# A change to a kernel

A Trainium2 kernel in Tile. Each change is traced through the code before it is run; then its result is given, and at the end why.

## The inputs

From the reference program:

~~~python
D_MODEL = 1024
BATCH = 1
SEQ = 1024
DEPTH = 1
DEC_BATCH = 1
DEC_SEQ = 64
PAST_LEN = 128
CHUNK = 64
RET_HEADS = 8
RET_DK = 64
RET_DV = 64
RET_QK = RET_HEADS * RET_DK
RET_WIDTH = RET_HEADS * RET_DV
RET_THETA = 10000.0
DIFF_HEADS = 4
DIFF_DK = 64
DIFF_DV = 2 * DIFF_DK
DIFF_QK = DIFF_HEADS * 2 * DIFF_DK
DIFF_WIDTH = DIFF_HEADS * DIFF_DV
ROPE_THETA = 500000.0
ROPE_DIM = DIFF_DK // 4
MIX_WIDTH = RET_WIDTH + DIFF_WIDTH
Q_BLOCK = 128
EPS = 1e-6
NEG_BIG = -1e30
IN_SIZES = (RET_QK, RET_QK, RET_WIDTH, RET_WIDTH, DIFF_QK, DIFF_QK, DIFF_WIDTH, DIFF_WIDTH)
IN_SPLITS = tuple(sum(IN_SIZES[:i + 1]) for i in range(len(IN_SIZES) - 1))
IN_WIDTH = sum(IN_SIZES)
kernel_name = 'hybrid_retention_diffattn_stream_step'
_first_inputs = setup_inputs
_narrow_inputs = setup_inputs
_drawn_inputs = setup_inputs
def setup_inputs(seed: int = 0) -> dict:
    key = jax.random.key(seed)
    ks = jax.random.split(key, 15)
    f32 = jnp.float32
    nrm = jax.random.normal
    return {
        'x_prompt': nrm(ks[0], (BATCH, SEQ, D_MODEL), f32),
        'x_sample': nrm(ks[1], (DEC_BATCH, DEC_SEQ, D_MODEL), f32),
        'cache_k': nrm(ks[2], (DEPTH, DEC_BATCH, PAST_LEN, DIFF_HEADS, DIFF_DV), f32),
        'cache_v': nrm(ks[3], (DEPTH, DEC_BATCH, PAST_LEN, DIFF_HEADS, DIFF_DV), f32),
        'state_ret': nrm(ks[4], (DEPTH, DEC_BATCH, RET_HEADS, RET_DK, RET_DV), f32),
        'norm_g': 1.0 + 0.02 * nrm(ks[5], (DEPTH, D_MODEL), f32),
        'w_in': nrm(ks[6], (DEPTH, D_MODEL, IN_WIDTH), f32) * (D_MODEL ** -0.5),
        'w_out': nrm(ks[7], (DEPTH, MIX_WIDTH, D_MODEL), f32) * (MIX_WIDTH ** -0.5),
        'ret_norm_g': 1.0 + 0.02 * nrm(ks[8], (DEPTH, RET_WIDTH), f32),
        'diff_norm_g': 1.0 + 0.02 * nrm(ks[9], (DEPTH, DIFF_DV), f32),
        'lam_q1': 0.1 * nrm(ks[10], (DEPTH, DIFF_DK), f32),
        'lam_k1': 0.1 * nrm(ks[11], (DEPTH, DIFF_DK), f32),
        'lam_q2': 0.1 * nrm(ks[12], (DEPTH, DIFF_DK), f32),
        'lam_k2': 0.1 * nrm(ks[13], (DEPTH, DIFF_DK), f32),
        'final_norm_g': 1.0 + 0.02 * nrm(ks[14], (D_MODEL,), f32),
    }
def setup_inputs(seed=0):
    import zlib
    import numpy as np
    out = dict(_first_inputs(seed))
    spreads = {}
    factors = {}
    for name, (base, spread) in spreads.items():
        noise = np.random.default_rng([zlib.crc32(name.encode()), seed]).standard_normal(out[name].shape)
        drawn = base * np.exp(spread * noise) if base else spread * noise
        out[name] = __import__('jax').numpy.asarray(drawn.astype(out[name].dtype))
    for name, factor in factors.items():
        out[name] = (out[name] * factor).astype(out[name].dtype)
    return out
def setup_inputs(seed=0):
    out = dict(_narrow_inputs(seed))
    wider = {'ret_norm_g': 8.85, 'diff_norm_g': 9.56, 'lam_q1': 12.0, 'final_norm_g': 3.23}
    for name, times in wider.items():
        mean = out[name].mean()
        out[name] = (mean + times * (out[name] - mean)).astype(out[name].dtype)
    return out
def setup_inputs(seed=0):
    import zlib
    import numpy as np
    out = dict(_drawn_inputs(seed))
    spreads = {}
    factors = {}
    for name, (base, spread) in spreads.items():
        noise = np.random.default_rng([zlib.crc32(name.encode()), seed]).standard_normal(out[name].shape)
        drawn = base * np.exp(spread * noise) if base else spread * noise
        out[name] = __import__('jax').numpy.asarray(drawn.astype(out[name].dtype))
    for name, factor in factors.items():
        out[name] = (out[name] * factor).astype(out[name].dtype)
    return out
~~~

## The kernel

This version passes the check below.

~~~python
import math
from contextlib import ExitStack
import numpy as np
import concourse.bass as bass
import concourse.tile as tile
from concourse import mybir
from concourse.masks import make_identity
from concourse._compat import with_exitstack
F32 = mybir.dt.float32
F32R = mybir.dt.float32r
AF = mybir.ActivationFunctionType
ALU = mybir.AluOpType
AX = mybir.AxisListType
PSUM = bass.MemoryType.PSUM
DRAM = bass.MemoryType.DRAM
D = 1024
SEQ = 1024
NS = 64
PAST = 128
NT = SEQ // 128
KD = D // 128
EPS = 1e-6
NEG_BIG = -1e30
LAMBDA_INIT = 0.8 - 0.6 * math.exp(-0.3 * 0)
RET_H = 8
DIFF_H = 4
WRING = 12
D_QK = 3500
D_SPLIT = 4600
D_SC = 2400
D_SOFT = 3500
D_SOFT2 = 7500
D_WT = 2200
D_WT2 = 1000
D_NORM = 4000
R_QK = 4500
R_T = 1900
R_AT = 1900
R_NORM = 4500
MIXA = 3
X8 = 4000
PACE = 7000
PACE_I = 1500
PACE_L = 1000
HOLD = {
    (0, 0, 1): 1658, (0, 0, 2): 1288, (0, 0, 3): 1174, (0, 1, 1): 1578, (0, 1, 2): 1158, (0, 1, 3): 1121,
    (0, 2, 1): 2079, (0, 2, 2): 1950, (0, 3, 1): 1764, (0, 3, 2): 1421, (0, 3, 3): 544, (0, 4, 1): 514,
    (0, 4, 2): 1440, (0, 4, 3): 1733, (0, 5, 2): 3393, (0, 5, 3): 584, (0, 6, 2): 4013, (0, 6, 3): 701,
    (0, 7, 1): 636, (0, 7, 2): 2262, (0, 8, 1): 279, (0, 8, 2): 685, (1, 0, 0): 290, (1, 1, 0): 826,
    (1, 1, 3): 437, (1, 2, 3): 888, (1, 3, 3): 511, (1, 5, 7): 653, (1, 6, 4): 511, (1, 7, 4): 935, (1, 8, 1): 805,
    (2, 0, 2): 495, (2, 1, 1): 478, (2, 2, 1): 398, (2, 2, 2): 698, (2, 3, 0): 259, (2, 3, 3): 386,
    (2, 4, 1): 1094, (2, 4, 2): 267, (2, 5, 1): 1015, (2, 7, 2): 535, (3, 0, 3): 412, (3, 1, 3): 1152,
    (3, 1, 5): 329, (3, 2, 3): 3488, (3, 2, 4): 478, (3, 3, 3): 1731, (3, 3, 4): 1235, (3, 4, 4): 798,
    (3, 5, 1): 887, (3, 6, 4): 511, (3, 7, 2): 1457, (3, 7, 4): 934, (3, 8, 4): 607, (4, 0, 2): 495,
    (4, 1, 1): 344, (4, 1, 3): 429, (4, 2, 1): 800, (4, 2, 2): 698, (4, 3, 2): 278, (4, 3, 3): 1793,
    (4, 4, 0): 1001, (4, 4, 1): 579, (4, 4, 2): 540, (4, 5, 3): 322, (4, 6, 2): 931, (4, 7, 1): 327,
    (4, 7, 2): 1613, (5, 0, 0): 439, (5, 0, 3): 447, (5, 1, 3): 689, (5, 1, 5): 812, (5, 2, 3): 684,
    (5, 6, 4): 1007, (5, 7, 2): 2143, (5, 7, 4): 649, (6, 0, 2): 495, (6, 1, 1): 344, (6, 1, 3): 429,
    (6, 2, 1): 800, (6, 2, 2): 698, (6, 3, 1): 627, (6, 3, 3): 694, (6, 4, 0): 706, (6, 4, 1): 760, (7, 0, 3): 734,
    (7, 1, 3): 398, (7, 2, 3): 878, (7, 2, 5): 1198, (7, 3, 3): 2172, (7, 3, 5): 385, (7, 4, 2): 1268,
    (7, 4, 4): 1986, (7, 5, 4): 3049, (7, 5, 6): 1548, (7, 6, 1): 1496, (7, 6, 3): 463, (7, 6, 4): 1190,
    (7, 6, 5): 650, (7, 6, 6): 371, (7, 6, 7): 888, (7, 7, 1): 872, (7, 7, 3): 402, (7, 7, 4): 268,
    (7, 7, 7): 3433, (7, 8, 4): 5546, (7, 8, 5): 849,
}
WARM = 24
POST0 = 6
HP, HM = 0, 0
WARM2, WARMK = 0, 2
WRAW = 3
PB = 3
QB = 5
GD = 7
GR = 2
SPACE = 0
SPACE0 = 4000
M_BUFS = 5
N0 = 4
WS_0 = 5
WS_D = 2
WS_R = 1
GORDER = [("R", 0), ("D", 0), ("R", 1), ("D", 1), ("R", 2), ("D", 2), ("R", 3), ("D", 3)]
@with_exitstack
def body(ctx, tc, I, O):
    nc = tc.nc
    pe, act, dve, pool = nc.tensor, nc.scalar, nc.vector, nc.gpsimd
    ctx.enter_context(tc.manual_schedule(engines={mybir.EngineType.PE}))
    class clk:
        t = 0.0
    def mm(out, lhsT, rhs, start, stop):
        n = 1
        for d in rhs.shape[1:]:
            n *= d
        clk.t += max(n, 256) / 2.37 if rhs.dtype == F32R else max(4 * n / 2.35, 214)
        pe.matmul(out, lhsT, rhs, start=start, stop=stop)
    def tr(out, in_):
        clk.t += 109
        pe.transpose(out, in_, ident)
    cp = ctx.enter_context(tc.tile_pool(name="cp", bufs=1))
    xp = ctx.enter_context(tc.tile_pool(name="xp", bufs=1))
    wp = ctx.enter_context(tc.tile_pool(name="wp", bufs=1))
    sp = ctx.enter_context(tc.tile_pool(name="sp", bufs=2))
    ps = ctx.enter_context(tc.tile_pool(name="ps", bufs=2, space=PSUM))
    dp = ctx.enter_context(tc.tile_pool(name="dp", bufs=1, space=DRAM))
    raw_w = {}
    def load_w(g, kk, parts=1):
        r = wp.tile([128, 2, 512], F32, tag="wraw", name=f"wr{g}_{kk}", bufs=WRAW)
        src = I["wg"][g, :, 2 * kk:2 * kk + 2] if g < 8 else I["wo"][g - 8, :, 2 * kk:2 * kk + 2]
        for p in range(parts):
            sl = slice(2 * p // parts, 2 * (p + 1) // parts)
            nc.sync.dma_start(r[:, sl], src[:, sl])
        raw_w[g, kk] = r
    wsp = {}
    def split_w_hi(g, k, eng=act):
        s = wp.tile([128, 2, 512], F32R, tag="wsp", name=f"ws{g}_{k}", bufs=WRING)
        w = raw_w[g, k // 2][:, k % 2, :]
        gain = (ng if g < 8 else og)[:, k:k + 1]
        if eng is act:
            act.activation(s[:, 0, :], w, AF.Copy, scale=gain)
        else:
            dve.tensor_scalar(s[:, 0, :], w, gain, None, ALU.mult)
        wsp[g, k] = s
    def split_w_lo(g, k):
        s = wsp[g, k]
        w, hi = raw_w[g, k // 2][:, k % 2, :], s[:, 0, :].bitcast(F32)
        gain = (ng if g < 8 else og)[:, k:k + 1]
        dve.scalar_tensor_tensor(s[:, 1, :], w, gain, hi, ALU.mult, ALU.subtract)
    def split_w(g, k):
        split_w_hi(g, k)
        split_w_lo(g, k)
    rstd = cp.tile([128, 9], F32, name="rstd")
    rstdh = cp.tile([128, 9], F32, name="rstdh")
    ssx = cp.tile([128, 9], F32, name="ssx")
    m05 = cp.tile([128, 9], F32, name="m05")
    pool.memset(m05, -0.5)
    early = cp.tile([128, 16], F32, name="early")
    nc.scalar.dma_start(early, I["early"])
    ng, og = early[:, 0:8], early[:, 8:16]
    dtab = cp.tile([128, 288], F32, name="dtab")
    dcs = dtab.rearrange("p (t a d) -> p t a d", t=9, a=2)
    wz = sp.tile([128, 256], mybir.dt.bfloat16, tag="mx", name="wz", bufs=2)
    pool.memset(wz, 0.0)
    wps = ps.tile([128, 512], F32, tag="o", name="wps", bufs=6 - M_BUFS)
    def warm(n):
        for _ in range(n):
            pe.matmul(wps[:, 0:256], wz[:, 0:128], wz, start=True, stop=True)
    warm(WARM)
    act.activation(rstd, m05, AF.Exp)
    pool.memset(rstd[64:128, 8:9], 0.0)
    pool.memset(rstdh[64:128, 8:9], 0.0)
    def rsq(out, ss, inv_n, n, rows):
        dve.tensor_scalar(out, ss, inv_n, EPS, ALU.mult, ALU.add)
        pool.tensor_tensor(out, out, m05[:rows, :n], ALU.pow)
    def split_x(hi, lo, xt):
        act.activation(hi, xt, AF.Copy)
        dve.tensor_tensor(lo, xt, hi.bitcast(F32), ALU.subtract)
    xh = xp.tile([128, 9, KD, 128], F32R, name="xh")
    xl = xp.tile([128, 8, KD, 128], F32R, name="xl")
    def x_hilo(i):
        if i < 8:
            return xh[:, i], xl[:, i]
        return xh[:, 8, :, 0:NS], xh[:, 8, :, NS:128]
    xraw = {}
    def load_x(i, half):
        n = 128 if i < 8 else NS
        ks = slice(4 * half, 4 * half + 4)
        xt = xp.tile([128, 4, 128], F32, tag="xraw", name=f"xraw{i}_{half}", bufs=2)
        nc.sync.dma_start(xt[:, :, :n], I["xtp"][i - N0][:, ks] if i < 8 else I["xts"][:, ks])
        xraw[i, half] = xt[:, :, :n]
    def prep_x(i, half):
        hi, lo = x_hilo(i)
        ks = slice(4 * half, 4 * half + 4)
        xt = xraw.pop((i, half))
        split_x(hi[:, ks], lo[:, ks], xt)
    xtok = {}
    def load_ss(i):
        rows = 128 if i < 8 else NS
        xtok[i] = wp.tile([128, D], F32, tag="wraw", name=f"xk{i}", bufs=WRAW)
        nc.sync.dma_start(xtok[i][:rows], I["xp"][128 * i:128 * i + 128] if i < 8 else I["xs"])
    def prep_ss(i):
        rows = 128 if i < 8 else NS
        xk = xtok.pop(i)
        act.activation(xk[:rows], xk[:rows], AF.Square, accum_out=ssx[:rows, i:i + 1])
        rsq(rstd[:rows, i:i + 1], ssx[:rows, i:i + 1], 1.0 / D, 1, rows)
        pool.tensor_scalar(rstdh[:rows, i:i + 1], rstd[:rows, i:i + 1], 0.5, None, ALU.mult)
    for k in range(KD):
        xt = xp.tile([128, N0, 128], F32, tag="xraw", name=f"x0_{k}", bufs=2)
        nc.sync.dma_start(xt, I["x0"][:, k])
        if k % 2 == 0:
            load_w(0, k // 2, 2)
        split_w_hi(0, k)
        split_x(xh[:, 0:N0, k], xl[:, 0:N0, k], xt)
        split_w_lo(0, k)
    ident = cp.tile([128, 128], F32, name="ident")
    make_identity(nc, ident)
    late = cp.tile([128, 1144], F32, name="late")
    load_ss(0)
    nc.sync.dma_start(late, I["late"])
    for half in range(2):
        load_x(N0, half)
    for i in range(1, N0):
        load_ss(i)
    rcs = late[:, 0:864].rearrange("p (t a d) -> p t a d", t=9, a=3)
    dec = late[:, 864:880].rearrange("p (a b) -> p a b", a=4)
    gam = late[:, 880:888].rearrange("p (a b) -> p a b", a=2)
    bmask, caus = late[:, 888:1016], late[:, 1016:1144]
    lamv = sp.tile([128, 4, 64], F32, tag="rqk", name="lamv", bufs=2)
    nc.sync.dma_start(lamv, I["lamv"])
    nc.sync.dma_start(dtab, I["dtab"])
    for j, (kind, _) in enumerate(GORDER):
        if kind == "D":
            pool.tensor_scalar(og[:, j:j + 1], og[:, j:j + 1], 1.0 - LAMBDA_INIT, None, ALU.mult)
    lp = sp.tile([128, 2, 64], F32, tag="mx", name="lp", bufs=2)
    ls = cp.tile([128, 2], F32, name="ls")
    nlam = cp.tile([128, 1], F32, name="nlam")
    lv = lamv.rearrange("p (a b) d -> p a b d", a=2)
    pool.tensor_tensor(lp, lv[:, :, 0, :], lv[:, :, 1, :], ALU.mult)
    dve.tensor_reduce(ls, lp, AX.X, ALU.add)
    act.activation(ls, ls, AF.Exp)
    pool.tensor_tensor(nlam, ls[:, 1:2], ls[:, 0:1], ALU.subtract)
    pool.tensor_scalar(nlam, nlam, -LAMBDA_INIT, None, ALU.add)
    qpads, turn = [], [0]
    for b in range(2):
        t = cp.tile([128, 2, 128], F32, name=f"qpad{b}")
        pool.memset(t, 0.0)
        qpads.append(t)
    S = [cp.tile([128, 128], F32, name=f"S{b}") for b in range(2)]
    mixd = dp.tile([7, 128, SEQ + NS], F32, name="mixd")
    yd = dp.tile([9, 128, 512], F32, name="yd")
    state = {}
    done = set()
    def proj(g, tiles):
        zz = {}
        for i in tiles:
            t = ztag(g, i)
            zz[i] = ps.tile([128, 512], F32, tag=t, name=f"z{g}_{i}", bufs=M_BUFS if t == "m" else 2)
        for k in range(KD):
            w = wsp[g, k]
            if g == 0 and tiles[0] == 0 and 1 <= k <= WARMK:
                warm(WARM2)
            for i in tiles:
                seq = [(xh, 0), (xl, 0), (xh, 1)] if i < 8 else [(xh, 0), (xh, 1)]
                for n, (xx, wi) in enumerate(seq):
                    mm(zz[i], xx[:, i, k], w[:, wi, :], start=(k == 0 and n == 0),
                       stop=(k == KD - 1 and n == len(seq) - 1))
                if i == 8 and k < 4:
                    split_w(g + 1, k + 4)
            if k < KD - 1:
                yield
        for i in tiles:
            z = zz[i]
            if i == 8:
                z = xp.tile([128, 512], F32, tag="xraw", name=f"zs{g}", bufs=2)
                act.activation(z[64:128], zz[i][64:128, :], AF.Copy)
                dve.tensor_tensor(z[0:64], z[64:128], zz[i][0:64, :], ALU.add)
            state[g, i] = z
    def gate_of(z, i, name, tag):
        th = sp.tile([128, 128], F32, tag="th", name=f"th{name}", bufs=1)
        gt = sp.tile([128, 128], F32, tag=tag, name=f"gt{name}", bufs=free0[tag])
        act.activation(th, z[:, 384:512], AF.Tanh, scale=rstdh[:, i:i + 1])
        dve.scalar_tensor_tensor(gt, th, 1.0, z[:, 384:512], ALU.add, ALU.mult)
        return gt
    mixbuf = {}
    vbuf = {}
    KHH, KLL = {}, {}
    def mix_out(g, i, mx, rows):
        tp = ps.tile([128, 512], F32, tag="m", name=f"mt{g}_{i}", bufs=M_BUFS)
        tr(tp[:, 0:128], mx)
        c, off = i // 2, 128 * (i % 2)
        if off == 0:
            mixbuf[g, c] = sp.tile([128, 256], F32, tag="mixT", name=f"mix{g}_{c}", bufs=5)
        with tc.high_priority(HM):
            act.activation(mixbuf[g, c][:, off:off + rows], tp[:, :rows], AF.Copy)
        done.add((g, i))
        rel("mx")
        if g < 7 and (i == 8 or i % 2 == 1):
            nc.sync.dma_start(mixd[g][:, 256 * c:256 * c + off + rows], mixbuf[g, c][:, :off + rows])
    def diff_post(g, h, i):
        z = state.pop((g, i))
        rows = 128 if i < 8 else NS
        r = rstd[:, i:i + 1]
        nm = f"{g}_{i}"
        if i == 0:
            vbuf[h] = sp.tile([128, NT, 128], F32, tag="vb", name=f"v{h}", bufs=1)
            KHH[h] = sp.tile([128, 2, SEQ], F32R, tag="khh", name=f"khh{h}", bufs=1)
            KLL[h] = sp.tile([128, 2, SEQ], F32R, tag="kll", name=f"kll{h}", bufs=1)
        if i < 8:
            vd = vbuf[h][:, i]
        else:
            vs = sp.tile([128, 128], F32, tag="vs", name=f"vs{h}", bufs=1)
            vd = vs
            cv = sp.tile([128, 128], F32, tag="cv", name=f"cv{h}", bufs=1)
            nc.sync.dma_start(cv, I["cv"][h])
        qk = sp.tile([128, 4, 64], F32, tag="qk", name=f"qk{nm}", bufs=QB)
        q = qk
        act.activation(q, z[:, 0:256].rearrange("p (c d) -> p c d", c=4), AF.Copy, scale=r)
        act.activation(vd, z[:, 256:384], AF.Copy, scale=r)
        gt = gate_of(z, i, nm, "gd")
        ta = sp.tile([128, 2, 4, 16], F32, tag="ta", name=f"ta{nm}", bufs=2)
        src = q[:, :, 0:16]
        C = dcs[:, i, 0].unsqueeze(1).to_broadcast([128, 4, 16])
        Sn = dcs[:, i, 1].unsqueeze(1).to_broadcast([128, 4, 16])
        dve.tensor_tensor(ta[:, 0], src, C, ALU.mult)
        for half in range(2):
            dve.tensor_tensor(ta[:, 1, :, 8 * half:8 * half + 8], q[:, :, 8 - 8 * half:16 - 8 * half],
                              Sn[:, :, 8 * half:8 * half + 8], ALU.mult)
        dve.tensor_tensor(src, ta[:, 0], ta[:, 1], ALU.add)
        nc.sync.dma_start(O["k"][h, :, i] if i < 8 else O["ks"][h], qk[:rows, 2:4].rearrange("p a b -> p (a b)"))
        if i == 7:
            nc.sync.dma_start(O["v"][h], vbuf[h])
        if i == 8:
            nc.sync.dma_start(O["vs"][h], vs[:rows])
        yield D_QK + (X8 if i == 8 else 0), dict(qs=1)
        T = ps.tile([128, 2, 128], F32, tag="m", name=f"T{nm}", bufs=M_BUFS)
        for c in range(2):
            tr(T[:, c, :], qk[:, 2 * c:2 * c + 2].rearrange("p a b -> p (a b)"))
        rel("q")
        qs = sp.tile([128, 2, 128], F32R, tag="qs", name=f"qs{nm}", bufs=2)
        khh, kll = KHH[h], KLL[h]
        o0, nk = (128 * i, 128 * (i + 1)) if i < 8 else (PAST, PAST + NS)
        if i == 8:
            ck = sp.tile([128, 2, PAST], F32, tag="rta", name=f"ck{h}", bufs=1)
            nc.sync.dma_start(ck, I["ck"][h])
            act.activation(khh[:, :, 0:PAST], ck, AF.Copy)
            dve.tensor_tensor(kll[:, :, 0:PAST], ck, khh[:, :, 0:PAST].bitcast(F32), ALU.subtract)
        for c in range(2):
            own, oth = slice(64 * c, 64 * c + 64), slice(64 - 64 * c, 128 - 64 * c)
            act.activation(qs[own, c], T[own, 0], AF.Copy, scale=0.125)
            dve.scalar_tensor_tensor(qs[oth, c], T[own, 0], 0.125, qs[own, c].bitcast(F32), ALU.mult, ALU.subtract)
            kc = khh[:, c, o0:o0 + rows]
            act.activation(kc[own], T[own, 1, :rows], AF.Copy)
            act.activation(kc[oth], T[own, 1, :rows], AF.Copy)
            for half in (own, oth):
                dve.tensor_tensor(kll[half, c, o0:o0 + rows], T[own, 1, :rows], kc[own].bitcast(F32), ALU.subtract)
        yield D_SPLIT, dict(p=2)
        blocks = [(128 * j, min(128, nk - 128 * j)) for j in range((nk + 127) // 128)]
        per = len(blocks) if len(blocks) <= 4 else (len(blocks) + 1) // 2
        segs = [blocks[b:b + per] for b in range(0, len(blocks), per)]
        ns = len(segs)
        P = []
        zz = sp.tile([128, 2, 2], F32, tag="zz", name=f"zz{nm}", bufs=2)
        nm_ = sp.tile([128, 2, 2], F32, tag="nm", name=f"nm{nm}", bufs=2)
        for c in range(2):
            p = sp.tile([128, 1024], F32, tag="p", name=f"p{nm}_{c}", bufs=PB)
            P.append(p)
            if i == 8 and c == 0:
                pool.memset(p[:, nk:256], 0.0)
            scs = []
            for n, bl in enumerate(segs):
                a, b = bl[0][0], bl[-1][0] + bl[-1][1]
                sc = ps.tile([128, 512], F32, tag="m", name=f"s{nm}_{c}_{n}", bufs=M_BUFS)
                scs.append((a, b, sc))
                mm(sc[:, 0:b - a], qs[:, c, :], khh[:, c, a:b], start=True, stop=False)
                mm(sc[:, 0:b - a], qs[:, c, :], kll[:, c, a:b], start=False, stop=True)
                if i < 8 and n == ns - 1:
                    dve.memset(sc[0:64, b - a - 64:b - a], NEG_BIG)
                dve.tensor_reduce(nm_[:, n, c:c + 1], sc[:, 0:b - a], AX.X, ALU.max, negate=True)
            mx_ = nm_[:, 0, c:c + 1]
            if ns == 2:
                dve.tensor_tensor(mx_, mx_, nm_[:, 1, c:c + 1], ALU.min)
            for n, (a, b, sc) in enumerate(scs):
                act.activation(p[:, a:b], sc[:, 0:b - a], AF.Exp, bias=mx_, accum_out=zz[:, n, c:c + 1])
            if c == 1:
                rel("qs")
            else:
                yield D_SC, {}
        rz = sp.tile([128, 3], F32, tag="rz", name=f"rz{nm}", bufs=3)
        if ns == 2:
            dve.tensor_tensor(zz[:, 0], zz[:, 0], zz[:, 1], ALU.add)
        dve.reciprocal(rz[:, 0:2], zz[:, 0])
        dve.scalar_tensor_tensor(rz[:, 2:3], zz[:, 0, 0:1], nlam, rz[:, 1:2], ALU.mult, ALU.mult)
        wt = P[0]
        for b0, bl in enumerate(segs):
            a, b = bl[0][0], bl[-1][0] + bl[-1][1]
            dve.scalar_tensor_tensor(wt[:, a:b], P[1][:, a:b], rz[:, 2:3], P[0][:, a:b], ALU.mult, ALU.add)
        rel("p")
        yield D_SOFT if ns == 1 else D_SOFT2, dict(wT=1)
        j = 0
        for b0, bl in enumerate(segs):
            if b0 > 0:
                yield D_WT2, dict(wT=1)
            tp = ps.tile([128, 4, 128], F32, tag="m", name=f"wt{nm}_{b0}", bufs=M_BUFS)
            wT = sp.tile([128, 4, 128], F32, tag="wT", name=f"wT{nm}_{b0}", bufs=2)
            for n, (a, w_) in enumerate(bl):
                tr(tp[:, n, :], wt[:, a:a + 128])
            if b0 == ns - 1:
                rel("p")
            with tc.high_priority(HP):
                nb = len(bl)
                if b0 == 0:
                    dve.tensor_copy(wT[:, :nb], tp[:, :nb])
                else:
                    act.activation(wT[:, :nb], tp[:, :nb], AF.Copy)
            yield D_WT, dict(o=1, mx=1) if b0 == 0 else {}
            if b0 == 0:
                o = ps.tile([128, 512], F32, tag="o", name=f"o{nm}", bufs=(6 - M_BUFS))
            for n, (a, w_) in enumerate(bl):
                if i < 8:
                    vj = vbuf[h][:, j, :]
                else:
                    vj = cv if j == 0 else vs
                mm(o[:, 0:128], wT[:, n, :], vj, start=(j == 0), stop=(j == len(blocks) - 1))
                j += 1
            rel("wT")
        ss = sp.tile([128, 2], F32, tag="ss", name=f"ss{nm}", bufs=2)
        junk = sp.tile([128, 128], F32, tag="junk", name=f"junk{nm}", bufs=1)
        act.activation(junk, o[:, 0:128], AF.Square, scale=rz[:, 0:1], accum_out=ss[:, 0:1])
        rsq(ss[:, 0:1], ss[:, 0:1], 1.0 / 128, 1, 128)
        pool.tensor_scalar(ss[:, 1:2], ss[:, 0:1], rz[:, 0:1], rstdh[:, i:i + 1], ALU.mult, ALU.mult)
        mx = sp.tile([128, 128], F32, tag="mx", name=f"mx{nm}", bufs=2)
        dve.scalar_tensor_tensor(mx, o[:, 0:128], ss[:, 1:2], gt, ALU.mult, ALU.mult)
        rel("gd")
        rel("o")
        yield D_NORM, {}
        mix_out(g, i, mx, rows)
    def ret_post(g, p, i):
        z = state.pop((g, i))
        rows = 128 if i < 8 else NS
        r = rstd[:, i:i + 1]
        nm = f"{g}_{i}"
        Sp = S[i // 8]
        if i == 8:
            nc.sync.dma_start(Sp, I["st"][p])
        if g == 0:
            qk = sp.tile([128, 4, 64], F32, tag="qk", name=f"qk{nm}", bufs=QB)
            if i == 0:
                vbuf[g, p] = sp.tile([128, NT, 128], F32, tag="vb", name="rv0", bufs=1)
            v2 = vbuf[g, p][:, i] if i < 8 else sp.tile([128, 128], F32, tag="vs", name="rvs0", bufs=1)
        else:
            qk = sp.tile([128, 4, 64], F32, tag="rqk", name=f"rqk{nm}", bufs=2)
            v2 = sp.tile([128, 128], F32, tag="rv", name=f"rv{nm}", bufs=2)
        q = qk
        dve.scalar_tensor_tensor(q, z[:, 0:256].rearrange("p (c d) -> p c d", c=4), r,
                                 dec[:, p].unsqueeze(2).to_broadcast([128, 4, 64]), ALU.mult, ALU.mult)
        par = turn[0] % 2
        turn[0] += 1
        act.activation(v2, z[:, 256:384], AF.Copy, scale=r)
        gt = gate_of(z, i, nm, "gr" if g else "gd")
        ta = sp.tile([128, 2, 4, 64], F32, tag="rta", name=f"rta{nm}", bufs=1)
        C = rcs[:, i, 0].unsqueeze(1).to_broadcast([128, 8, 32])
        dve.tensor_tensor(ta[:, 0].rearrange("p a (b d) -> p (a b) d", b=2), q.rearrange("p a (b d) -> p (a b) d", b=2),
                           C, ALU.mult)
        for half in range(2):
            dve.tensor_tensor(ta[:, 1, :, 32 * half:32 * half + 32], q[:, :, 32 - 32 * half:64 - 32 * half],
                              rcs[:, i, 1 + half].unsqueeze(1).to_broadcast([128, 4, 32]), ALU.mult)
        dve.tensor_tensor(q, ta[:, 0], ta[:, 1], ALU.add)
        yield R_QK + (X8 if i == 8 else 0), dict(rt=1)
        T = ps.tile([128, 2, 128], F32, tag="m", name=f"T{nm}", bufs=M_BUFS)
        for c in range(2):
            tr(T[:, c, :], qk[:, 2 * c:2 * c + 2].rearrange("p a b -> p (a b)"))
        qT = sp.tile([128, 128], F32, tag="rqT", name=f"rqT{nm}", bufs=2)
        kT = sp.tile([128, 128], F32, tag="rkT", name=f"rkT{nm}", bufs=2)
        qp = qpads[par]
        act.activation(kT[:, :], T[:, 1], AF.Copy)
        act.activation(qT[:, :], T[:, 0], AF.Copy)
        for hh in range(2):
            act.activation(qp[64 * hh:64 * hh + 64, hh, :], T[64 * hh:64 * hh + 64, 0], AF.Copy)
        yield R_T, {}
        sc = ps.tile([128, 512], F32, tag="m", name=f"s{nm}", bufs=M_BUFS)
        s2 = sc[:, :256].rearrange("p (a b) -> p a b", a=2)
        mm(s2, kT[:, :], qp[:, :, :], start=True, stop=True)
        U = sc[:, 256:384]
        mm(U, qk[:, 2:4].rearrange("p a b -> p (a b)"), v2, start=True, stop=True)
        at = sp.tile([128, 2, 128], F32, tag="at", name=f"at{nm}", bufs=2)
        dve.tensor_tensor(at[:, :, :], s2, caus[:, :].unsqueeze(1).to_broadcast([128, 2, 128]),
                          ALU.mult)
        yield R_AT, dict(mx=1)
        o = sc[:, 384:512]
        first = i == 0
        if not first:
            mm(o[:, 0:128], qT[:, :], Sp, start=True, stop=False)
        for hh in range(2):
            sl = slice(64 * hh, 64 * hh + 64)
            mm(o[:, sl], at[:, hh], v2[:, sl], start=first, stop=(first or hh == 1))
        rel("rv" if g else "q")
        rel("rt")
        gcol = gam[:, 0 if i < 8 else 1, p:p + 1]
        if first:
            dve.scalar_tensor_tensor(Sp, U, gcol, bmask, ALU.mult, ALU.mult)
        else:
            dve.tensor_tensor(Sp, Sp, U, ALU.add)
            dve.scalar_tensor_tensor(Sp, Sp, gcol, bmask, ALU.mult, ALU.mult)
        if i == 7:
            nc.sync.dma_start(O["stp"][p], Sp)
        if i == 8:
            nc.sync.dma_start(O["sts"][p], Sp)
        ss = sp.tile([128, 2], F32, tag="ss", name=f"ss{nm}", bufs=2)
        junk = sp.tile([128, 128], F32, tag="junk", name=f"junk{nm}", bufs=1)
        for hh in range(2):
            act.activation(junk[:, 64 * hh:64 * hh + 64], o[:, 64 * hh:64 * hh + 64], AF.Square,
                           accum_out=ss[:, hh:hh + 1])
        rsq(ss, ss, 1.0 / 64, 2, 128)
        pool.tensor_scalar(ss, ss, rstdh[:, i:i + 1], None, ALU.mult)
        mx = sp.tile([128, 128], F32, tag="mx", name=f"mx{nm}", bufs=2)
        for hh in range(2):
            sl = slice(64 * hh, 64 * hh + 64)
            dve.scalar_tensor_tensor(mx[:, sl], o[:, sl], ss[:, hh:hh + 1], gt[:, sl], ALU.mult, ALU.mult)
        rel("gr" if g else "gd")
        yield R_NORM, {}
        mix_out(g, i, mx, rows)
    live, last = [], {}
    free0 = dict(o=(6 - M_BUFS), p=PB, gd=GD, gr=GR, q=QB, qs=2, wT=2, rv=2, rt=2, mx=2)
    free = dict(free0)
    def rel(name):
        free[name] += 1
    def grab(need):
        if any(free[k] < v for k, v in need.items()):
            return False
        for k, v in need.items():
            free[k] -= v
        return True
    pace = [0.0]
    def due(e):
        at = max(e[0], last.get((e[4], e[1]), -1e9) + SPACE)
        return max(at, pace[0]) if e[4] == "D" and e[1] == 0 else at
    def step(e):
        if e[4] == "D" and e[1] == 0:
            pace[0] = max(pace[0], clk.t - PACE) + PACE + (PACE_L if e[6] == 7 else PACE_I) * (e[5] if e[5] < 8 else 1)
        last[e[4], e[1]] = clk.t
        d = next(e[2], None)
        if d is None:
            live.remove(e)
        else:
            e[0], e[1], e[3] = clk.t + d[0] + HOLD.get((e[6], e[5], e[1] + 1), 0), e[1] + 1, d[1]
    def pump(force=False):
        prev, ready = {}, []
        for e in list(live):
            if e[1] < prev.get(e[4], 1 << 30) and all(free[k] >= v for k, v in e[3].items()):
                if force:
                    ready.append(e)
                elif due(e) <= clk.t:
                    grab(e[3])
                    step(e)
            prev[e[4]] = e[1]
        if force and live:
            if not ready:
                raise RuntimeError("the weave is stuck")
            e = min(ready, key=due)
            clk.t = max(clk.t, e[0])
            grab(e[3])
            step(e)
    def weave(gen):
        for _ in gen:
            pump()
            start_posts()
    queue, zfree, posted = [], dict(z=2, m=3), [-1e9]
    def ztag(g, i):
        return "m" if g == 0 and i in (2, 3, 4) else "z"
    def start_posts(force=False):
        while queue:
            g, kind, idx, i = queue[0]
            need = dict(gd=1, q=1) if kind == "D" or g == 0 else dict(gr=1, rv=1)
            now = force or g > 0 or i >= POST0
            if not now and clk.t < posted[0] + SPACE0:
                return
            if kind == "D" and i == 0:
                while any(e[4] == "D" for e in live):
                    pump(True)
            if not grab(need):
                if not now:
                    return
                pump(True)
                continue
            force = False
            gen = diff_post(g, idx, i) if kind == "D" else ret_post(g, idx, i)
            d = next(gen)
            live.append([clk.t + d[0] + HOLD.get((g, i, 0), 0), 0, gen, d[1], kind, i, g])
            zfree[ztag(g, i)] += 1
            posted[0] = clk.t
            queue.pop(0)
    first = list(range(9))
    yss = cp.tile([128, 9, 3], F32, name="yss")
    def prep_mix(i):
        rows = 128 if i < 8 else NS
        hi, lo = x_hilo(i)
        for half in range(2):
            ng_ = 4 - half
            m = xp.tile([128, 4, 128], F32, tag="xraw", name=f"mraw{i}_{half}", bufs=2)
            src = mixd[4 * half:4 * half + ng_, :, 128 * i:128 * i + rows].rearrange("g p t -> p g t")
            nc.sync.dma_start(m[:, 0:ng_, :rows], src)
            split_x(hi[:, 4 * half:4 * half + ng_], lo[:, 4 * half:4 * half + ng_], m[:, 0:ng_, :rows])
    def prep_last(i):
        while (7, i) not in done:
            start_posts()
            pump(True)
        rows = 128 if i < 8 else NS
        hi, lo = x_hilo(i)
        split_x(hi[:, 7], lo[:, 7], mixbuf[7, i // 2][:, 128 * (i % 2):128 * (i % 2) + rows])
    def outproj(n, i):
        rows = 128 if i < 8 else NS
        last = n == 1 and i == 7
        y = wp.tile([128, 2, 512], F32, tag="wraw", name=f"y{n}_{i}", bufs=WRAW)[:rows]
        nc.sync.dma_start(y[:, n], (I["xp"][128 * i:128 * i + 128] if i < 8 else I["xs"])[:, 512 * n:512 * n + 512])
        if n == 1:
            nc.sync.dma_start(y[:, 0], yd[i, :rows])
        halves = [(0, 512)] if not last else [(0, 256), (256, 512)]
        for hf, (a, b) in enumerate(halves):
            z = ps.tile([128, 512], F32, tag="z", name=f"zo{n}_{i}_{hf}", bufs=2)
            for k in range(8):
                w = wsp[8 + n, k]
                seq = [(xh, 0), (xl, 0), (xh, 1)] if i < 8 else [(xh, 0), (xh, 1)]
                for q_, (xx, wi) in enumerate(seq):
                    mm(z[:, 0:b - a], xx[:, i, k], w[:, wi, a:b], start=(k == 0 and q_ == 0),
                       stop=(k == 7 and q_ == len(seq) - 1))
                if i == first[8] and n == 0 and k < 4:
                    split_w(9, k + 4)
                yield
            if i == 8:
                t = xp.tile([NS, 512], F32, tag="xraw", name=f"zs8_{n}", bufs=2)
                act.activation(t, z[64:128], AF.Copy)
                dve.tensor_tensor(y[:, n], y[:, n], t, ALU.add)
            yy = y[:, n, a:b]
            dve.tensor_tensor(yy, z[:rows, 0:b - a], yy, ALU.add)
            act.activation(z[:rows, 0:b - a], yy, AF.Square, accum_out=yss[:rows, i, n + hf:n + hf + 1])
            g_ = late[:rows, 512 * n + a:512 * n + b]
            if n == 0:
                dve.tensor_tensor(y[:, 1], yy, g_, ALU.mult)
                nc.sync.dma_start(yd[i, :rows], y[:, 1])
            else:
                dve.tensor_tensor(yy, yy, g_, ALU.mult)
        if n == 1:
            s_ = ssx[:rows, i:i + 1]
            dve.tensor_reduce(s_, yss[:rows, i, 0:2 + hf], AX.X, ALU.add)
            rsq(s_, s_, 1.0 / D, 1, rows)
            out = O["y"][128 * i:128 * i + 128] if i < 8 else O["ys"]
            act.activation(y[:, 0], y[:, 0], AF.Copy, scale=s_)
            (nc.scalar if last else nc.sync).dma_start(out[:, 0:512], y[:, 0])
            dve.tensor_scalar(y[:, 1], y[:, 1], s_, None, ALU.mult)
            nc.sync.dma_start(out[:, 512:1024], y[:, 1])
    for g, (kind, idx) in enumerate(GORDER):
        for tiles in ([list(range(N0))] if g == 0 else [[i] for i in range(N0)]) + [[i] for i in range(N0, 9)]:
            i = tiles[-1]
            if g == 0:
                nxt = [i + 1, i + 2] if i == N0 - 1 else [i + 2]
                for t in nxt:
                    if t < 9:
                        for half in range(2):
                            if t > N0:
                                load_x(t, half)
                            prep_x(t, half)
                        load_ss(t)
                for t in tiles:
                    prep_ss(t)
            lead = WS_0 if g == 0 else WS_D if kind == "D" else WS_R
            for kk in range(4):
                if i == (lead + 2 * kk - 1 if kk < 2 else 5 + kk):
                    load_w(g + 1, kk)
            if lead <= i < lead + 4:
                split_w(g + 1, i - lead)
            if g == 7 and i >= 9 - MIXA:
                prep_mix(i - 9 + MIXA)
            for i in tiles:
                while zfree[ztag(g, i)] == 0:
                    start_posts(True)
                zfree[ztag(g, i)] -= 1
            weave(proj(g, tiles))
            for i in tiles:
                queue.append((g, kind, idx, i))
            start_posts()
            pump()
    while any(e[4] == "R" for e in live) or any(q[1] == "R" for q in queue):
        start_posts()
        pump(True)
    nc.sync.dma_start(late[:, 0:1024], I["fng"])
    prep_last(0)
    for n in range(2):
        for j, i in enumerate(first if n == 0 else [0, 8] + list(range(1, 8))):
            if n == 0:
                if j + MIXA < 9:
                    prep_mix(first[j + MIXA])
                if j + 1 < 9:
                    prep_last(first[j + 1])
                if 4 <= j < 8:
                    split_w(9, j - 4)
                if j in (3, 5, 7, 8):
                    load_w(9, {3: 0, 5: 1, 7: 2, 8: 3}[j])
            weave(outproj(n, i))
def _rot(pos, dim, theta):
    f = np.float32
    e = (np.arange(0, dim, 2, dtype=f) / f(dim)).astype(f)
    inv = (f(1) / np.power(np.float64(theta), e.astype(np.float64)).astype(f)).astype(f)
    ang = (pos[:, None] * inv[None, :]).astype(f).astype(np.float64)
    return np.cos(ang).astype(f), np.sin(ang).astype(f)
def _consts():
    f = np.float32
    pos = np.concatenate([np.arange(SEQ), PAST + np.arange(NS), np.zeros(64)]).astype(f)
    def tab(dim, theta):
        c, s = _rot(pos, dim, theta)
        t = np.stack([np.concatenate([c, c], 1), np.concatenate([-s, s], 1)], 1)
        return np.ascontiguousarray(t.reshape(9, 128, 2, dim).transpose(1, 0, 2, 3))
    lg = np.log1p(-np.exp2(-5.0 - np.arange(RET_H)))
    t = np.arange(128)[:, None]
    qd = np.exp(lg[None] * (t + 1.0)).reshape(128, 4, 2)
    kd = (np.exp(lg[None] * (-1.0 - t)) * 0.125).reshape(128, 4, 2)
    dec = np.concatenate([qd, kd], 2).astype(f)
    gam = np.stack([np.exp(lg * 128), np.exp(lg * NS)]).reshape(2, 4, 2)
    gam = np.repeat(gam.transpose(2, 0, 1), 64, axis=0).astype(f)
    hd = np.arange(128) // 64
    bm = (hd[:, None] == hd[None, :]).astype(f)
    ca = (np.arange(128)[:, None] <= np.arange(128)[None, :]).astype(f)
    rc = tab(64, 10000.0)
    rc = np.concatenate([rc[:, :, 0:1, :32], rc[:, :, 1:2, :32], rc[:, :, 1:2, 32:]], 2)
    return tab(16, 500000.0), (rc, dec, gam, bm, ca)
_INS = dict(wg=(8, 128, 8, 512), wo=(2, 128, 8, 512), x0=(128, 8, N0, 128), xtp=(8 - N0, 128, 8, 128), xts=(128, 8, 64), xp=(1024, 1024),
            xs=(64, 1024), early=(128, 16), dtab=(128, 288), late=(128, 1144), ck=(4, 128, 2, 128), cv=(4, 128, 128), st=(4, 128, 128),
            lamv=(128, 4, 64), fng=(128, 1024))
_OUTS = dict(y=(1024, 1024), ys=(64, 1024), stp=(4, 128, 128), sts=(4, 128, 128), k=(4, 128, 8, 128),
             v=(4, 128, 8, 128), ks=(4, 64, 128), vs=(4, 64, 128))
def _layout(a):
    w = a["w_in"][0]
    cols, rows = [], []
    for kind, i in GORDER:
        if kind == "D":
            cols.append(np.concatenate([np.arange(b + 128 * i, b + 128 * i + 128) for b in (2048, 2560, 3072, 3584)]))
            rows.append(np.arange(512 + 128 * i, 640 + 128 * i))
        else:
            cols.append(np.concatenate([np.arange(b + 128 * i, b + 128 * i + 128) for b in (0, 512, 1024, 1536)]))
            rows.append(np.arange(128 * i, 128 * i + 128))
    d = {}
    d["wg"] = np.stack([w[:, c].reshape(8, 128, 512).transpose(1, 0, 2) for c in cols])
    wo = a["w_out"][0][np.concatenate(rows)].reshape(8, 128, 2, 512)
    d["wo"] = wo.transpose(2, 1, 0, 3)
    x, xs = a["x_prompt"][0], a["x_sample"][0]
    d["xtp"] = x[128 * N0:].reshape(8 - N0, 128, 8, 128).transpose(0, 3, 2, 1)
    d["xts"] = xs.reshape(64, 8, 128).transpose(2, 1, 0)
    d["xp"], d["xs"] = x, xs
    ck = a["cache_k"][0, 0].reshape(PAST, 4, 2, 64).transpose(1, 3, 2, 0)
    d["ck"] = np.concatenate([ck, ck], 1)
    d["cv"] = a["cache_v"][0, 0].transpose(1, 0, 2)
    st = np.zeros((4, 128, 128), a["state_ret"].dtype)
    sr = a["state_ret"][0, 0].reshape(4, 2, 64, 64)
    st[:, :64, :64], st[:, 64:, 64:] = sr[:, 0], sr[:, 1]
    d["st"] = st
    d["x0"] = x[:128 * N0].reshape(N0, 128, 8, 128).transpose(3, 2, 0, 1)
    def pack(*parts):
        return np.concatenate([np.broadcast_to(p, (128,) + p.shape[-1:]) if p.ndim == 1 else p.reshape(128, -1)
                               for p in parts], 1)
    dcs, rest = _consts()
    rg = a["ret_norm_g"][0].reshape(4, 128)
    og = np.stack([a["diff_norm_g"][0] if kind == "D" else rg[i] for kind, i in GORDER], 1)
    d["early"] = pack(a["norm_g"][0].reshape(8, 128).T, og)
    d["dtab"] = dcs.reshape(128, 288)
    d["late"] = pack(*rest)
    d["lamv"] = np.broadcast_to(np.stack([a[k][0] for k in ("lam_q1", "lam_k1", "lam_q2", "lam_k2")]), (128, 4, 64))
    d["fng"] = np.broadcast_to(a["final_norm_g"], (128, 1024))
    return {k: np.ascontiguousarray(v) for k, v in d.items()}
def kernel(**inputs):
    import concourse.bacc as _bacc
    import concourse.tile as _tile
    from concourse.bass_utils import run_bass_kernel_spmd as _run
    arrays = _layout({k: np.asarray(v) for k, v in inputs.items()})
    nc = _bacc.Bacc("TRN2", target_bir_lowering=False, num_devices=1)
    ins, outs = {}, {}
    for k, s in _INS.items():
        assert arrays[k].shape == s and arrays[k].dtype == np.float32, (k, arrays[k].shape)
        ins[k] = nc.dram_tensor(f"in_{k}", s, F32, kind="ExternalInput").ap()
    for k, s in _OUTS.items():
        outs[k] = nc.dram_tensor(f"out_{k}", s, F32, kind="ExternalOutput").ap()
    with _tile.TileContext(nc) as tc:
        body(tc, ins, outs)
    r = _run(nc, [{f"in_{k}": v for k, v in arrays.items()}], core_ids=[0]).results[0]
    o = {k: np.asarray(r[f"out_{k}"]) for k in _OUTS}
    def blocks(s):
        return np.stack([s[:, :64, :64], s[:, 64:, 64:]], 1).reshape(1, 1, 8, 64, 64)
    k, v = (o[n].transpose(2, 1, 0, 3).reshape(1, 1, SEQ, DIFF_H, 128) for n in "kv")
    ks, vs = (o[n].transpose(1, 0, 2)[None, None] for n in ("ks", "vs"))
    return (o["y"][None], o["ys"][None], blocks(o["stp"]), blocks(o["sts"]), k, v, ks, vs)
~~~

## The check

Each version is built for the chip and then run in the instruction-level simulator with its race detector on. The run must end, and the outputs must be finite and agree with the reference within bounds. A version can fail by a data race, a semaphore race, a deadlock, NaN or inf, wrong values, a read of memory that it has not written, or a refusal by the build. The simulator fills memory that was never written with NaN and refuses most reads of bytes that still belong to an earlier tile. Tile gives a tile its slot at its first write; tiles of one tag take their slots in the order in which the code first writes them, while other ready work may be reordered; a deadlock over slots is found when the kernel is built. The race detector takes semaphore waits and drains, with what follows from them, as order. Queue order serves between TensorE's matmuls and transposes, except in the row-tile case below; on another engine it does not order a compute instruction's write after an earlier compute instruction's read, whatever the distance. It also counts as data races, when nothing orders them, two engines on one PSUM bank and 32-partition quadrant, reads included; two matmuls from different row tiles of one tiling mode into one bank and quadrant; and two Pool instructions in which different Q7 cores both read or both write the same 16 partitions, the cores being counted from each operand's start partition. A wait on an engine's compute instruction covers its earlier compute instructions. Most reads of SBUF or PSUM bytes last written under another tensor's name are refused, padding included.

## Change 1, to the kernel above

~~~diff
--- before.py
+++ after.py
@@ -43,24 +43,27 @@
 PACE_I = 1500
 PACE_L = 1000
 HOLD = {
-    (0, 0, 1): 1658, (0, 0, 2): 1288, (0, 0, 3): 1174, (0, 1, 1): 1578, (0, 1, 2): 1158, (0, 1, 3): 1121,
-    (0, 2, 1): 2079, (0, 2, 2): 1950, (0, 3, 1): 1764, (0, 3, 2): 1421, (0, 3, 3): 544, (0, 4, 1): 514,
-    (0, 4, 2): 1440, (0, 4, 3): 1733, (0, 5, 2): 3393, (0, 5, 3): 584, (0, 6, 2): 4013, (0, 6, 3): 701,
-    (0, 7, 1): 636, (0, 7, 2): 2262, (0, 8, 1): 279, (0, 8, 2): 685, (1, 0, 0): 290, (1, 1, 0): 826,
-    (1, 1, 3): 437, (1, 2, 3): 888, (1, 3, 3): 511, (1, 5, 7): 653, (1, 6, 4): 511, (1, 7, 4): 935, (1, 8, 1): 805,
-    (2, 0, 2): 495, (2, 1, 1): 478, (2, 2, 1): 398, (2, 2, 2): 698, (2, 3, 0): 259, (2, 3, 3): 386,
-    (2, 4, 1): 1094, (2, 4, 2): 267, (2, 5, 1): 1015, (2, 7, 2): 535, (3, 0, 3): 412, (3, 1, 3): 1152,
-    (3, 1, 5): 329, (3, 2, 3): 3488, (3, 2, 4): 478, (3, 3, 3): 1731, (3, 3, 4): 1235, (3, 4, 4): 798,
-    (3, 5, 1): 887, (3, 6, 4): 511, (3, 7, 2): 1457, (3, 7, 4): 934, (3, 8, 4): 607, (4, 0, 2): 495,
-    (4, 1, 1): 344, (4, 1, 3): 429, (4, 2, 1): 800, (4, 2, 2): 698, (4, 3, 2): 278, (4, 3, 3): 1793,
-    (4, 4, 0): 1001, (4, 4, 1): 579, (4, 4, 2): 540, (4, 5, 3): 322, (4, 6, 2): 931, (4, 7, 1): 327,
-    (4, 7, 2): 1613, (5, 0, 0): 439, (5, 0, 3): 447, (5, 1, 3): 689, (5, 1, 5): 812, (5, 2, 3): 684,
-    (5, 6, 4): 1007, (5, 7, 2): 2143, (5, 7, 4): 649, (6, 0, 2): 495, (6, 1, 1): 344, (6, 1, 3): 429,
-    (6, 2, 1): 800, (6, 2, 2): 698, (6, 3, 1): 627, (6, 3, 3): 694, (6, 4, 0): 706, (6, 4, 1): 760, (7, 0, 3): 734,
-    (7, 1, 3): 398, (7, 2, 3): 878, (7, 2, 5): 1198, (7, 3, 3): 2172, (7, 3, 5): 385, (7, 4, 2): 1268,
-    (7, 4, 4): 1986, (7, 5, 4): 3049, (7, 5, 6): 1548, (7, 6, 1): 1496, (7, 6, 3): 463, (7, 6, 4): 1190,
-    (7, 6, 5): 650, (7, 6, 6): 371, (7, 6, 7): 888, (7, 7, 1): 872, (7, 7, 3): 402, (7, 7, 4): 268,
-    (7, 7, 7): 3433, (7, 8, 4): 5546, (7, 8, 5): 849,
+    (0, 0, 0): 2369, (0, 0, 1): 1658, (0, 0, 2): 1288, (0, 0, 3): 3820, (0, 1, 1): 1578, (0, 1, 2): 1158,
+    (0, 1, 3): 1121, (0, 2, 1): 2079, (0, 2, 2): 1950, (0, 3, 1): 2375, (0, 3, 2): 1421, (0, 3, 3): 544,
+    (0, 4, 1): 514, (0, 4, 2): 1440, (0, 5, 1): 525, (0, 5, 2): 3393, (0, 5, 3): 584, (0, 6, 1): 625,
+    (0, 6, 2): 4013, (0, 6, 3): 701, (0, 7, 1): 636, (0, 7, 2): 2262, (0, 8, 1): 279, (0, 8, 2): 685,
+    (1, 0, 0): 290, (1, 0, 3): 656, (1, 1, 0): 826, (1, 1, 3): 437, (1, 2, 0): 411, (1, 2, 3): 888, (1, 3, 3): 511,
+    (1, 5, 7): 653, (1, 6, 4): 511, (1, 7, 2): 1232, (1, 8, 1): 805, (2, 0, 0): 771, (2, 0, 1): 825,
+    (2, 0, 2): 495, (2, 1, 1): 478, (2, 2, 1): 398, (2, 2, 2): 698, (2, 3, 0): 259, (2, 3, 1): 615, (2, 3, 3): 386,
+    (2, 4, 1): 1094, (2, 4, 2): 267, (2, 7, 2): 535, (3, 0, 3): 412, (3, 1, 3): 1152, (3, 1, 5): 329,
+    (3, 2, 3): 3488, (3, 2, 4): 478, (3, 3, 3): 1731, (3, 3, 4): 1235, (3, 4, 4): 1130, (3, 4, 6): 934,
+    (3, 5, 1): 887, (3, 6, 1): 1932, (3, 6, 2): 606, (3, 6, 4): 1013, (3, 7, 1): 1866, (3, 7, 2): 1787,
+    (3, 7, 4): 934, (3, 8, 4): 607, (4, 0, 0): 342, (4, 0, 1): 860, (4, 0, 2): 495, (4, 1, 0): 790,
+    (4, 1, 1): 1134, (4, 1, 2): 484, (4, 1, 3): 726, (4, 2, 1): 800, (4, 2, 2): 1544, (4, 3, 2): 278,
+    (4, 3, 3): 1793, (4, 4, 0): 1001, (4, 4, 1): 579, (4, 4, 2): 540, (4, 5, 3): 322, (4, 6, 2): 931,
+    (4, 7, 1): 327, (4, 7, 2): 1613, (5, 0, 0): 439, (5, 0, 3): 447, (5, 1, 5): 812, (5, 2, 3): 684,
+    (5, 6, 4): 1007, (5, 7, 2): 2143, (5, 7, 4): 649, (5, 8, 1): 539, (6, 0, 0): 547, (6, 0, 2): 495,
+    (6, 1, 1): 344, (6, 1, 3): 429, (6, 2, 1): 216, (6, 2, 2): 698, (6, 3, 1): 627, (6, 3, 3): 694, (6, 4, 0): 706,
+    (6, 4, 1): 760, (6, 7, 2): 1141, (7, 0, 3): 734, (7, 1, 3): 398, (7, 2, 0): 234, (7, 2, 3): 878,
+    (7, 2, 5): 1198, (7, 3, 3): 2172, (7, 3, 5): 385, (7, 4, 2): 1268, (7, 4, 4): 1986, (7, 5, 4): 3049,
+    (7, 5, 6): 1548, (7, 5, 7): 1799, (7, 6, 1): 1496, (7, 6, 3): 463, (7, 6, 4): 1190, (7, 6, 5): 650,
+    (7, 6, 6): 371, (7, 6, 7): 2445, (7, 7, 1): 872, (7, 7, 3): 402, (7, 7, 4): 3554, (7, 7, 7): 2473,
+    (7, 8, 3): 1405, (7, 8, 4): 7198, (7, 8, 5): 1344,
 }
 WARM = 24
 POST0 = 6
@@ -146,10 +149,14 @@
     warm(WARM)
     act.activation(rstd, m05, AF.Exp)
     pool.memset(rstd[64:128, 8:9], 0.0)
-    pool.memset(rstdh[64:128, 8:9], 0.0)
-    def rsq(out, ss, inv_n, n, rows):
-        dve.tensor_scalar(out, ss, inv_n, EPS, ALU.mult, ALU.add)
-        pool.tensor_tensor(out, out, m05[:rows, :n], ALU.pow)
+    irh = cp.tile([128, 9], F32, name="irh")
+    irhs = cp.tile([128, 2, 9], F32, name="irhs")
+    epsh = cp.tile([128, 9], F32, name="epsh")
+    for t in (rstdh, irh, irhs, epsh):
+        pool.memset(t, 1.0)
+    def rsq(out, ms, eps=EPS):
+        pool.tensor_scalar(out, ms, eps, None, ALU.add)
+        pool.tensor_tensor(out, out, m05[:ms.shape[0], :ms.shape[1]], ALU.pow)
     def split_x(hi, lo, xt):
         act.activation(hi, xt, AF.Copy)
         dve.tensor_tensor(lo, xt, hi.bitcast(F32), ALU.subtract)
@@ -179,9 +186,15 @@
     def prep_ss(i):
         rows = 128 if i < 8 else NS
         xk = xtok.pop(i)
-        act.activation(xk[:rows], xk[:rows], AF.Square, accum_out=ssx[:rows, i:i + 1])
-        rsq(rstd[:rows, i:i + 1], ssx[:rows, i:i + 1], 1.0 / D, 1, rows)
-        pool.tensor_scalar(rstdh[:rows, i:i + 1], rstd[:rows, i:i + 1], 0.5, None, ALU.mult)
+        c = slice(i, i + 1)
+        act.activation(xk[:rows], xk[:rows], AF.Square, scale=D ** -0.5, accum_out=ssx[:rows, c])
+        rsq(rstd[:rows, c], ssx[:rows, c])
+        pool.tensor_scalar(rstdh[:rows, c], rstd[:rows, c], 0.5, None, ALU.mult)
+        pool.tensor_scalar(ssx[:rows, c], ssx[:rows, c], EPS, 2.0, ALU.add, ALU.mult)
+        pool.tensor_tensor(irh[:rows, c], ssx[:rows, c], rstd[:rows, c], ALU.mult)
+        pool.tensor_scalar(irhs[:rows, 0, c], irh[:rows, c], 128 ** -0.5, None, ALU.mult)
+        pool.tensor_scalar(irhs[:rows, 1, c], irh[:rows, c], 64 ** -0.5, None, ALU.mult)
+        pool.tensor_scalar(epsh[:rows, c], irh[:rows, c], irh[:rows, c], EPS, ALU.mult, ALU.mult)
     for k in range(KD):
         xt = xp.tile([128, N0, 128], F32, tag="xraw", name=f"x0_{k}", bufs=2)
         nc.sync.dma_start(xt, I["x0"][:, k])
@@ -366,7 +379,8 @@
         rz = sp.tile([128, 3], F32, tag="rz", name=f"rz{nm}", bufs=3)
         if ns == 2:
             dve.tensor_tensor(zz[:, 0], zz[:, 0], zz[:, 1], ALU.add)
-        dve.reciprocal(rz[:, 0:2], zz[:, 0])
+        dve.reciprocal(rz[:, 1:2], zz[:, 0, 1:2])
+        pool.tensor_scalar(rz[:, 0:1], zz[:, 0, 0:1], epsh[:, i:i + 1], zz[:, 0, 0:1], ALU.mult, ALU.mult)
         dve.scalar_tensor_tensor(rz[:, 2:3], zz[:, 0, 0:1], nlam, rz[:, 1:2], ALU.mult, ALU.mult)
         wt = P[0]
         for b0, bl in enumerate(segs):
@@ -403,9 +417,8 @@
             rel("wT")
         ss = sp.tile([128, 2], F32, tag="ss", name=f"ss{nm}", bufs=2)
         junk = sp.tile([128, 128], F32, tag="junk", name=f"junk{nm}", bufs=1)
-        act.activation(junk, o[:, 0:128], AF.Square, scale=rz[:, 0:1], accum_out=ss[:, 0:1])
-        rsq(ss[:, 0:1], ss[:, 0:1], 1.0 / 128, 1, 128)
-        pool.tensor_scalar(ss[:, 1:2], ss[:, 0:1], rz[:, 0:1], rstdh[:, i:i + 1], ALU.mult, ALU.mult)
+        act.activation(junk, o[:, 0:128], AF.Square, scale=irhs[:, 0, i:i + 1], accum_out=ss[:, 0:1])
+        rsq(ss[:, 1:2], ss[:, 0:1], rz[:, 0:1])
         mx = sp.tile([128, 128], F32, tag="mx", name=f"mx{nm}", bufs=2)
         dve.scalar_tensor_tensor(mx, o[:, 0:128], ss[:, 1:2], gt, ALU.mult, ALU.mult)
         rel("gd")
@@ -487,9 +500,8 @@
         junk = sp.tile([128, 128], F32, tag="junk", name=f"junk{nm}", bufs=1)
         for hh in range(2):
             act.activation(junk[:, 64 * hh:64 * hh + 64], o[:, 64 * hh:64 * hh + 64], AF.Square,
-                           accum_out=ss[:, hh:hh + 1])
-        rsq(ss, ss, 1.0 / 64, 2, 128)
-        pool.tensor_scalar(ss, ss, rstdh[:, i:i + 1], None, ALU.mult)
+                           scale=irhs[:, 1, i:i + 1], accum_out=ss[:, hh:hh + 1])
+        rsq(ss, ss, epsh[:, i:i + 1])
         mx = sp.tile([128, 128], F32, tag="mx", name=f"mx{nm}", bufs=2)
         for hh in range(2):
             sl = slice(64 * hh, 64 * hh + 64)
@@ -524,7 +536,8 @@
     def pump(force=False):
         prev, ready = {}, []
         for e in list(live):
-            if e[1] < prev.get(e[4], 1 << 30) and all(free[k] >= v for k, v in e[3].items()):
+            ahead = 2 if e[4] == "D" and e[5] == 8 and e[1] == 0 else 0
+            if e[1] + ahead < prev.get(e[4], 1 << 30) and all(free[k] >= v for k, v in e[3].items()):
                 if force:
                     ready.append(e)
                 elif due(e) <= clk.t:
@@ -610,7 +623,7 @@
                 dve.tensor_tensor(y[:, n], y[:, n], t, ALU.add)
             yy = y[:, n, a:b]
             dve.tensor_tensor(yy, z[:rows, 0:b - a], yy, ALU.add)
-            act.activation(z[:rows, 0:b - a], yy, AF.Square, accum_out=yss[:rows, i, n + hf:n + hf + 1])
+            act.activation(z[:rows, 0:b - a], yy, AF.Square, scale=D ** -0.5, accum_out=yss[:rows, i, n + hf:n + hf + 1])
             g_ = late[:rows, 512 * n + a:512 * n + b]
             if n == 0:
                 dve.tensor_tensor(y[:, 1], yy, g_, ALU.mult)
@@ -620,7 +633,7 @@
         if n == 1:
             s_ = ssx[:rows, i:i + 1]
             dve.tensor_reduce(s_, yss[:rows, i, 0:2 + hf], AX.X, ALU.add)
-            rsq(s_, s_, 1.0 / D, 1, rows)
+            rsq(s_, s_)
             out = O["y"][128 * i:128 * i + 128] if i < 8 else O["ys"]
             act.activation(y[:, 0], y[:, 0], AF.Copy, scale=s_)
             (nc.scalar if last else nc.sync).dma_start(out[:, 0:512], y[:, 0])
~~~

### Trace

1. Hunks in order.
 - `HOLD`: emission delays per (group, tile, stage). It alters the order in which the posts' steps are emitted and which posts hold slots when.
 - Set-up: `rstdh` is now memset whole to 1.0. New `cp` tiles `irh` [128,9], `irhs` [128,2,9] and `epsh` [128,9] are memset on Pool. `rsq` becomes two Pool instructions.
 - `prep_ss`: Square with scale D^-0.5, then Pool chains into `rstd`, `rstdh`, `ssx`, `irh`, `irhs`, `epsh`.
 - `diff_post`: `rz[:, 0:1]` holds eps·irh²·z² and is written by Pool. The Square scale is `irhs[:, 0, i]`.
 - `ret_post`: Square scale `irhs[:, 1, i]`, eps `epsh`.
 - `pump`: `ahead = 2` for a D tile 8 at stage 0.
 - `outproj`: Square scale D^-0.5, then `rsq(s_, s_)`.

2. Space, in bytes per partition.
 - `xp`+`wp`: xh 36864, xl 32768, xraw 4096, wraw 12288, wsp 49152, in all 135168.
 - `cp` before: four of 36 (144), early 64, dtab 1152, ident 512, late 4576, ls and nlam 12, qpads 2048, S 1024, yss 108, in all 9640.
 - `sp`: rqk 2048, mx 1024, th 512, gd 3584, gr 1024, mixT 5120, vb 4096, khh and kll 16384, vs and cv 1024, qk 5120, ta 1024, rta 2048, qs 2048, p 12288, wT 4096, junk 512, rv, rqT and rkT 3072, at 2048, small ones 116, in all 67188.
 - The sum is 211996. Rounding the small tiles up to 32 bytes adds 356, giving 212352. The new tiles add 64+96+64 = 224, giving 212576.
 - The Trainium skill's SBUF page gives about 208 KiB usable, 212992. It fits, with only a few hundred bytes left.

3. Does every new name have a writer? `for t in (rstdh, irh, irhs, epsh): pool.memset(t, 1.0)` fills all 128 rows before any `prep_ss`. Tile 8 writes only `[:64]`, so rows 64-127 of column 8 keep 1.0. `ssx` is not memset, but every read is `[:rows]`, after the accumulator wrote those rows. No unwritten read appears.

4. Algebra of `prep_ss`. Square with 1/32 gives ms = Σx²/1024. `rsq(rstd, ssx)` gives (ms+eps)^-0.5, and `ssx` itself is untouched because out differs from ms. Then ssx = 2(ms+eps), irh = 2(ms+eps)·rstd = 2/rstd = 1/rstdh. `epsh` = irh²·EPS. The order of the Pool lines matters: `rstd` is taken before `ssx` is overwritten, and it is.

5. Algebra in `diff_post`. The Square accumulates irh²/128·Σo². `rz[:, 0:1]` = z·epsh·z. ss1 = (irh²(mean o² + eps·z²))^-0.5 = rstdh·(mean o² + eps·z²)^-0.5. The old product was rz0·rstdh·(mean(o²)/z² + eps)^-0.5, which is the same. The term -λ·z0/z1 uses `rz[:, 1:2]`, still a reciprocal of `zz[:, 0, 1:2]`. For ns = 2 the sum of the two `zz` halves precedes both reads. Equal values.

6. `ret_post`: irh²/64·Σo² + irh²·eps, to the power -0.5, gives rstdh·(mean o²+eps)^-0.5 for the two columns. `m05[:128, :2]` matches. In `outproj`, `yss` sums to the mean, and `rsq(s_, s_)` adds EPS and takes the power in place. The old 1/D factor is moved into the scale. Tile 7 of the last pass reduces three columns, all written.

7. Do the padding rows of tile 8 yield NaN now that `rstdh` is 1.0 rather than 0.0 there? `rstd` is 0 in those rows, so q, k and v are 0. In the retention o = 0, and ss = (0+1)^-0.5 = 1. In the D group the scores are 0 and z is positive, so rz0 > 0 and the power is finite. `gate_of` takes tanh of finite `z[64:128]`, which the Copy wrote. `mx` rows 64-127 end in columns of `tp` beyond `:rows`, which are not copied out. Finite and unused.

8. Operand legality. Pool reads and writes only SBUF: `ss`, `rz`, `zz`, `ssx` and the constants; `zz` and `ss` are accumulator outputs in SBUF. `pool.tensor_scalar(rz..., epsh, zz)` has two pointer scalars, both fp32. `epsh` takes one pointer and one immediate. The ACT scale `irhs[:, 0, i:i + 1]` is [128,1]. `AF.Square` needs no other table function.

9. Do the Pool neighbours race across Q7 cores? The GPSIMD page warns that successive Pool instructions are no barrier when a different core wrote the bytes. All operands in the new chains start at partition 0, so core k handles the same 16 partitions each time. The one operand starting at 64 is `rstd[64:128, 8:9]`, and its memset is unchanged. Removing the offset memset of `rstdh` takes away such a case.

10. Cross-engine order. Pool writes `rz[:, 0:1]` while VectorE writes columns 1 and 2 of the same tile; columns are disjoint. The reader is `rsq(ss[:, 1:2], ss[:, 0:1], rz[:, 0:1])`, also Pool. Tile generates semaphores from recorded accesses. Slot order: `dve.reciprocal` is still the first write of `rz`, with bufs=3 and the same last stage, so nothing new holds it longer.

11. `pump`. Tile 8's first step writes `khh[:, :, 0:PAST]`, which tile 7's scores read. Stage 1 to 2 of tile 7 issues c=0, stage 2 to 3 issues c=1. `e[1] + ahead < prev` needs prev ≥ 3, so both score sets are emitted first. This is stricter than before. Can it stick? The oldest D entry sees 1<<30 and tile 8 at stage 0 holds only gd and q, which no live D stage asks for. A forced pump finds the older tile ready.

12. `HOLD` and PSUM slots. A retention `sc` tile of tag m is held from its score matmul until o is emitted; five m tiles held at once, each waiting for work behind PE's next m tile, would lock PE. Delays for that gap (key stage 2, even g): group 0 is unchanged, with (0, 6, 2) at 4013; (4, 2, 2) rises to 1544, (4, 1, 2) is 484, (6, 7, 2) is 1141. All stay well below 4013, though the neighbouring work differs. Counting the m tiles held at once inside 3.4 µs by hand is not conclusive; no five were found. The z and o tags stay counted by `zfree` and `free`.

13. `vb` hands over from `rv0` to group 1. R tile 7 emits o about 4500+2536+4162 = 11.2 µs after its post, while the first D tile reads `vbuf` after about 16 µs plus a projection of group 1 before it. The new (1, 0, 3) delay only pushes that later. (0, 6, 1) pushes R6's o to 12.9 µs after an earlier post, still ahead of R7's.

14. Weighing. The algebra, the row padding, the operands and the space all close, the last with a few hundred bytes. The riskiest new access is the Pool write of `rz[:, 0:1]` read two stages later, closed by the same engine's `rsq` and Tile's tracked dependency. The remaining risk is a slot deadlock from the changed `HOLD` order. The forecast is a pass.

Verdict before the run: it passes the check (chance of passing: 82 in 100).

### Result

The version passed the check. It also gave the right result on a Trainium2 chip.

## Why change 1 passed

A near version was refused by the build:

~~~text
AssertionError: tensor_scalar on nc.gpsimd: op0=add and op1=pow must each be one of bypass, add, subtract, mult, max, min, is_equal, is_gt, is_ge, is_le, is_lt, the Pool engine's TENSOR_SCALAR op set (neuron-cc: NCC_IXCG966 "Instruction engine check failed (Pool)"; a bit-vector op pair is a Vector-engine-only form there, NCC_IBIR766). not_equal and the bit-vector ops run on nc.vector.tensor_scalar; divide, pow, mod and abs_max on neither engine's tensor_scalar
  line 749, in kernel: body(tc, ins, outs)
  line 632, in body: prep_ss(t)
  line 168, in prep_ss: rsq(rstd[:rows, c], ssx[:rows, c])
  line 136, in rsq: pool.tensor_scalar(out, ms, eps, -0.5, ALU.add, ALU.pow)
~~~

From that version to this one (the hunks that bear on the fault; 2 others are left out):

~~~diff
--- before.py
+++ after.py
@@ -134,5 +156,6 @@
         pool.memset(t, 1.0)
     def rsq(out, ms, eps=EPS):
-        pool.tensor_scalar(out, ms, eps, -0.5, ALU.add, ALU.pow)
+        pool.tensor_scalar(out, ms, eps, None, ALU.add)
+        pool.tensor_tensor(out, out, m05[:ms.shape[0], :ms.shape[1]], ALU.pow)
     def split_x(hi, lo, xt):
         act.activation(hi, xt, AF.Copy)
~~~

The easiest place to break was the new `rsq`. Before the change, `dve.tensor_scalar` scaled and added EPS and only the power ran on Pool. The change moves the add to Pool as well, which invites fusing add and power into one instruction.

The near version did that with `pool.tensor_scalar(out, ms, eps, -0.5, ALU.add, ALU.pow)`. The build refused it at the first call, `rsq(rstd[:rows, c], ssx[:rows, c])`. The message gives the deciding rule: each op of a Pool `tensor_scalar` must be in a listed set. That set has add and mult but not pow, and pow runs on neither engine's `tensor_scalar`.

The passing version keeps the Pool `tensor_scalar` to `ALU.add` with None. It then takes the power with `pool.tensor_tensor(out, out, m05[:ms.shape[0], :ms.shape[1]], ALU.pow)`, against the tile that `pool.memset(m05, -0.5)` fills. The kernel before the change took its power the same way. The other new Pool `tensor_scalar` lines use only add and mult.

The values hold because `irh` is 1/`rstdh`, so the power yields `rstdh`·(mean o² + eps·z²)^-0.5 directly in `diff_post` (z = 1 in `ret_post`). The `pool.memset(t, 1.0)` loop keeps tile 8's padding rows finite.

The trace in hindsight. The forecast was right. Steps 4 to 6, the algebra, and step 7, the padding rows, account for the values.

One detail of step 14 is false: `rz[:, 0:1]` is read two stages after its write only where the tile has one segment. For tiles 4 to 7, which have two, the read comes four stages later; the dependency that closes it is the same. Recounted: 211996 + 356 + 224 = 212576 bytes, a few hundred under the usable space of about 208 KiB; R7's o at 4500 + 2536 + 4162 = 11198; R6's at 12938.

Step 8 checked memories, pointers and dtypes but never whether add, mult and pow are allowed in the Pool forms used, which is the near version's fault. Step 12 rested on an inconclusive count and step 13 on estimated times; the pass settles both for this build. The chip's right result is separate evidence.

To carry over. When a change moves arithmetic into a Pool `tensor_scalar`, check both ops against that instruction's own op set. In this kernel pow is accepted in Pool's `tensor_tensor` and refused in `tensor_scalar`.
